# A change to a kernel

A Trainium2 kernel in raw Bass. Each change is traced through the code before it is run; then its result is given, and at the end why.

## The inputs

From the reference program:

~~~python
D_MODEL = 1024
BATCH = 1
SEQ = 512
DEPTH = 1
CHUNK = 64
Q_BLOCK = 128
EPS = 1e-6
POOL_WIDTH = D_MODEL // 4
POOL_WINDOWS = (2, 4, 8, 16)
POOL_GROUPS = len(POOL_WINDOWS)
POOL_GROUP = POOL_WIDTH // POOL_GROUPS
GLA_WIDTH = D_MODEL // 4
GLA_HEADS = 4
GLA_HEAD_DIM = GLA_WIDTH // GLA_HEADS
GLA_GATE_RANK = 16
GLA_TAU = 16.0
FOX_WIDTH = D_MODEL - POOL_WIDTH - GLA_WIDTH
FOX_HEAD_DIM = 64
FOX_HEADS = FOX_WIDTH // FOX_HEAD_DIM
D_FF = ((-(-8 * D_MODEL // 3)) + 255) // 256 * 256
IN_SIZES = (POOL_WIDTH,
            GLA_WIDTH, GLA_WIDTH, GLA_WIDTH, GLA_WIDTH,
            GLA_GATE_RANK,
            FOX_WIDTH, FOX_WIDTH, FOX_WIDTH,
            FOX_HEADS)
IN_WIDTH = sum(IN_SIZES)
MLA_HEADS = 8
MLA_NOPE = 64
MLA_ROPE = 32
MLA_V = 64
MLA_Q_RANK = 384
MLA_KV_RANK = 256
ROPE_BASE = 10000.0
MLA_WIDTH = MLA_HEADS * MLA_V
DSA_HEADS = 8
DSA_HEAD_DIM = 64
DSA_WIDTH = DSA_HEADS * DSA_HEAD_DIM
IDX_HEADS = 8
IDX_DIM = 32
TOPK_MAX = 256
REL_BUCKETS = 32
def setup_inputs(seed=0):
    out = dict(first_inputs(seed))
    for name, value in second_inputs(seed + 1).items():
        if name != "x":
            out[name + "_2"] = value
    return out
def setup_inputs(seed=0):
    import zlib
    import numpy as np
    out = dict(_drawn_inputs(seed))
    spreads = {}
    factors = {'ln1': 3.177,
     'b_a': 3.667,
     'gla_gn': 7.651,
     'ln2': 3.874,
     'norm_g_2': 4.293,
     'g_q_lat_2': 8.0,
     'g_kv_lat_2': 8.0}
    for name, (base, spread) in spreads.items():
        noise = np.random.default_rng([zlib.crc32(name.encode()), seed]).standard_normal(out[name].shape)
        drawn = base * np.exp(spread * noise) if base else spread * noise
        out[name] = __import__('jax').numpy.asarray(drawn.astype(out[name].dtype))
    for name, factor in factors.items():
        out[name] = (out[name] * factor).astype(out[name].dtype)
    return out
~~~

## The kernel

This version passes the check below. Parts that the changes do not touch are left out, as marked.

~~~python
from contextlib import ExitStack
import numpy as np
import concourse.bass as bass
from concourse import mybir
from concourse.alu_op_type import AluOpType as ALU
F32 = mybir.dt.float32
F32R = mybir.dt.float32r
BF16 = mybir.dt.bfloat16
ACT = mybir.ActivationFunctionType
AX = mybir.AxisListType.X
D = 1024
T = 512
# ... lines 13 to 41 left out
    def tick(self, *names):
        self.n += self.by
        for name in names:
            self.value[name] = self.n
        return self.sem, self.by
# ... lines 47 to 53 left out
    def wait_ge(self, *points):
        if self.counting:
            return
        need = {}
        for point in points:
            if point is None:
                continue
            signal, name = point
            value = signal.total if name is None else signal.value[name]
            if value > max(self.passed.get(id(signal), 0), need.get(id(signal), (0, 0))[1]):
                need[id(signal)] = signal, value
        for key, (signal, value) in need.items():
            self.passed[key] = value
            self.e.wait_ge(signal.sem, value)
# ... lines 68 to 73 left out
class Ring:
    def __init__(self, bufs):
        self.bufs, self.free, self.n = bufs, [None] * len(bufs), 0
    def ready(self, count=1):
        return all(self.free[(self.n + i) % len(self.bufs)] != "taken" for i in range(count))
    def take(self):
        i = self.n % len(self.bufs)
        self.n += 1
        free = self.free[i]
        assert free != "taken", "a buffer is taken before it was released"
        self.free[i] = "taken"
        return i, self.bufs[i], free
    def give(self, i, point):
        self.free[i] = point
# ... lines 88 to 109 left out
def f32(ap):
    return ap.bitcast(F32)
def turned_at(hl, kb):
    return 128 + 640 * kb if hl == 0 else 1920 - 768 * kb
def strided(t, first, step, n):
    a = t[:, first:first + 128]
    return bass.AP(tensor=a.tensor, offset=a.offset, ap=[a.ap[0], [step, n], [1, 128]])
def build(nc, wall, xT, vecs, wa, wp, relb, cf, cph, coh, cb, scratch, outT):
    plan = []
    ctx = ExitStack()
    with ctx:
        KB = 1024
        place = {"at": 16896}
        def at(name, shape, dt, off):
            return nc.alloc_sbuf_tensor_at(name, shape, dt, offset=off)
        def fixed(name, shape, dt=F32):
            size = int(np.prod(shape[1:])) * (2 if dt == BF16 else 4)
            t = at(name, shape, dt, place["at"])
            place["at"] += (size + 31) // 32 * 32
            return t
        X = fixed("X", [128, NK, T])
        HH = fixed("HH", [128, NK, T], F32R)
        HL = fixed("HL", [128, NK, T], F32R)
# ... lines 133 to 146 stand in the diff
        Rf_at = place["at"]
        Rf = fixed("Rf", [128, T])
        rtok = fixed("rtok", [128, 24])
        acc0 = fixed("acc0", [128, T])
        acc1_at = place["at"]
        acc = [acc0, fixed("acc1", [128, T])]
        sq_at = [place["at"], place["at"] + 4 * T]
        sqb = [fixed("sq0", [128, T]), fixed("sq1", [128, T])]
        tmp_at = place["at"]
        tmpb = [fixed("tmp0", [128, T]), fixed("tmp1", [128, T])]
        tmp_r = [at(f"tmp{i}_r", [128, T], F32R, tmp_at + 4 * T * i) for i in range(2)]
        small = fixed("small", [128, 32])
        wi = fixed("wi", [128, 4, 8])
        m8 = fixed("m8", [128, 8])
        sel = fixed("sel", [128, 8])
        w_sm = at("w_sm", [128, NK, 32], F32, acc1_at + KB)
        rbs = fixed("rbs", [32, 8])
        wa_sb = at("wa_sb", [128, 256], F32, Rf_at)
        wp_sb = at("wp_sb", [128, 2, 128], F32, Rf_at + KB)
        gmask = at("gmask", [128, 128], F32, acc1_at)
        gones = at("gones", [128, 128], F32, acc1_at + 512)
        R = (place["at"] + 511) // 512 * 512
        assert R + 94 * KB <= 229368, R + 94 * KB - 229368
        def sub(name, shape, dt, off):
            return at(name, shape, dt, R + int(off * KB))
        MH = sub("MH", [128, 8, T], F32R, 0)
        ML = sub("ML", [128, 8, T], F32R, 16)
        g_bc = [sub("g_bc", [128, T], F32, 8), sub("g_b2", [128, T], F32, 30)]
        g_e = [sub("g_e", [128, T], F32, 10), sub("g_e2", [128, T], F32, 26)]
        g_qi = sub("g_qi", [128, T], F32, 12)
        g_ki = sub("g_ki", [128, T], F32, 14)
        g_qe = [sub("g_qe", [128, T], F32, 72), sub("g_qe2", [128, T], F32, 24)]
        g_kh = sub("g_kh", [128, T], F32, 74)
        g_kt = sub("g_kt", [128, 4, 128], F32, 28)
        g_q = sub("g_q", [128, 2, T], F32, 32)
        g_k = sub("g_k", [128, 2, T], F32, 36)
        g_g = sub("g_g", [128, 2, T], F32, 40)
        g_v = sub("g_v", [128, 4, 256], F32, 44)
        f_st = [sub(f"f_st{i}", [128, 2, T], F32, o) for i, o in enumerate((84, 8, 32, 40))]
        f_v = sub("f_v", [128, 4, T], F32, 56)
        f_s1 = [[sub(f"f_s1{i}{hl}", [128, T], F32R, o) for hl, o in enumerate(os)] for i, os in
                enumerate(((36, 38), (44, 46)))]
        f_m1 = [[sub(f"f_m1{i}{hl}", [128, T], F32R, o) for hl, o in enumerate(os)] for i, os in
                enumerate(((76, 78), (80, 82)))]
        f_s2 = [[sub(f"f_s2{i}{hl}", [128, T], F32R, o) for hl, o in enumerate(os)] for i, os in
# ... lines 192 to 197 stand in the diff
        fw1 = sub("fw1", [128, T], F32, 4)
        fw2 = sub("fw2", [128, T], F32, 6)
        fw3 = sub("fw3", [128, T], F32, 92)
        parts = [sub(f"part{j}", [128, T], F32R, 16 + 2 * j) for j in range(3)]
        PT = sub("PT", [128, 2560], F32, 84)
        g_S = sub("g_S", [128, 8, 128], F32, 76)
        g_at = sub("g_at", [128, 2, 4, 128], F32, 80)
        icnt = sub("icnt", [128, 2, T], F32, 84)
        rset = sub("rset", [128, T], F32, 88)
        p_u = sub("p_u", [128, 2, 16 + T], F32, 48)
        p_a = [sub(f"p_a{i}", [128, 2, 16 + T], F32, 52.25 + 4.25 * i) for i in range(2)]
        smz = sub("smz", [128, T], F32, 90)
        GH = sub("GH", [128, FH, T], F32R, 0)
        GL = sub("GL", [128, FH, T], F32R, 22)
        fg = [sub(f"fg{i}", [128, T], F32, 44 + 2 * i) for i in range(3)]
        fs = [sub(f"fs{i}", [128, T], F32, 50 + 2 * i) for i in range(3)]
        fa = [sub(f"fa{i}", [128, T], F32, 56 + 2 * i) for i in range(3)]
        i_q = sub("i_q", [128, 2, T], F32, 0)
        i_s = sub("i_s", [128, T], F32, 4)
# ... lines 217 to 228 left out
        sq0, sq1 = (at(f"sq{i}_late", [128, T], F32R, o) for i, o in enumerate(sq_at))
# ... lines 230 to 239 left out
        a_k = [sub(f"a_k{i}", [128, T], F32, 54 + 4 * i) for i in range(4)]
        a_v = sub("a_v", [128, 4, T], F32, 68)
        a_half = [sub(f"a_h{i}", [128, T], F32, o) for i, o in enumerate((8, 10, 4, 6, 68, 70, 72, 74))]
        YBH = sub("YBH", [128, 4, T], F32R, 52)
        YBL = sub("YBL", [128, 4, T], F32R, 60)
        zb = [sub(f"zb{i}", [128, T], F32, 76 + 2 * i) for i in range(2)]
        Pc = [sub(f"Pc{i}", [128, T], F32, o) for i, o in enumerate((80, 82, 0))]
        g_late = [sub(f"g_late{i}", [128, T], F32, 80 + 2 * i) for i in range(4)]
        RQ = sub("RQ", [128, T], F32, 42)
        RK = sub("RK", [128, T], F32, 50)
        oh = sub("oh", [32, REL], F32, 36)
        brow = sub("brow", [8, REL], F32, 39)
        MGH = sub("MGH", [128, 8, T], F32R, 0)
        MGL = sub("MGL", [128, 8, T], F32R, 16)
        rows = nc.dram_tensor("rows", (8, REL), F32, kind="Internal").ap()
        bank = [ctx.enter_context(nc.psum_tensor(f"bank{i}", [128, 512], F32)) for i in range(8)]
        signals = []
        def signal(name, by=1):
            signals.append(Signal(ctx.enter_context(nc.semaphore(name)), by))
            return signals[-1]
# ... lines 260 to 265 stand in the diff
        keys_in = signal("keys_in", 16)
        copies_out = [signal(f"copies_out{h}", 16) for h in range(8)]
        bias_in = [signal(f"bias_in{i}", 16) for i in range(2)]
        y_out, y_out_a = signal("y_out", 16), signal("y_out_a", 16)
        w_first = signal("w_first", 16)
        w_hi, w_low_v, w_low_g = signal("w_hi"), signal("w_low_v"), signal("w_low_g")
        fill = signal("fill")
        hi, low = signal("hi"), signal("low")
        square, square_v, total_v, total_g = signal("square"), signal("square_v"), signal("total_v"), signal("total_g")
        dense, sums = signal("dense"), signal("sums")
        norm_a, norm_v = signal("norm_a"), signal("norm_v")
        out_v, out_a = signal("out_v"), signal("out_a")
        tanh, silu = signal("tanh"), signal("silu")
        forget_p, forget_a, forget_v = signal("forget_p"), signal("forget_a"), signal("forget_v")
        stack_a, stack_v = signal("stack_a"), signal("stack_v")
        bstack_a, bstack_v = signal("bstack_a"), signal("bstack_v")
        bstack_in = [signal(f"bstack_in{i}", 16) for i in range(3)]
        gla_p, gla_a, gla_v = signal("gla_p"), signal("gla_a"), signal("gla_v")
        pool_p, pool_a, pool_v, pool_g = signal("pool_p"), signal("pool_a"), signal("pool_v"), signal("pool_g")
        logits, turned, mixed = signal("logits"), signal("turned"), signal("mixed")
# ... lines 286 to 394 left out
        def norm(name, a, ready, r, n, at_eps=0, halves=None):
            i, b = column_sums(name, a, ready, halves)
            do("norm", name=name, r=r, n=n, b=b, bias=eps[:, at_eps:at_eps + 1])
            t_ring.give(i, norm_a(name + " ln"))
        def token_norm(name, of, r, at_c):
            i, t, free = tmp_ring.take()
            do("token_norm", name=name, of=of, r=r, at_c=at_c, t=t, free=free)
# ... lines 402 to 427 left out
        scaled("sm", smz[:, :], 1.0, norm=norm_a("n1"))(sm_b)
        s_ring.give(sm_i, out_v("sm"))
        for (name, _, dst, scale), b in zip(firsts, early):
            scaled(name, dst, scale, norm=norm_a("n1"))(b)
        do("ranks")
        d_ring.free = [out_v("pu0"), out_v("pu1")]
        y_ring.free = [out_v("gk0"), None]
# ... lines 435 to 444 left out
        def gla_pair(hp):
# ... lines 446 to 458 left out
            for hl in range(2):
                do("gla_cut", hp=hp, hl=hl, b=taken[hl][1])
                s_ring.give(taken[hl][0], gla_v(("att", hp, hl)))
                if hl == 0:
                    do("gla_kh", hp=hp, t4=t4)
                    tmp_ring.give(i, gla_v(("kh", hp)))
# ... lines 465 to 513 left out
        n1 = norm_a("n1")
# ... lines 515 to 727 left out
        def ffn_norm(between):
            (m1, _, free1), (m2, _, free2) = tmp_ring.take(), tmp_ring.take()
            halves = tmp_r[m1], tmp_r[m2]
            do("sums_halves", name="n2", a=acc[0], ready=total_v(("n2", 7)), hi=halves[0], lo=halves[1], free1=free1,
# ... lines 732 to 785 left out
        n3 = norm_a("n3")
        do("rel_in")
        e_ring = Ring([bank[6], bank[7], bank[0], bank[1]])
        e_ring.free = y_ring.free + d_ring.free
# ... lines 790 to 807 left out
        y_ring.free, d_ring.free = e_ring.free[0:2], e_ring.free[2:4]
# ... lines 809 to 945 left out
        i, b, free = t_ring.take()
# ... lines 947 to 949 left out
        is_ring.free = [s_ring.free[0], y_ring.free[0], s_ring.free[1], y_ring.free[1]]
        relu_ring = Ring(i_t)
        relu_ring.free = [None, None, istack_v(("q", 0)), istack_v(("q", 1))]
        weave(index_scores(), side, 1.0)
        s_ring.free, y_ring.free = is_ring.free[0::2], is_ring.free[1::2]
# ... lines 955 to 957 left out
        pc_ring.free = [None, None, idx_v((1, 7))]
# ... lines 959 to 1142 left out
        def split_low(u):
            return unit_low[u](u)
        def sync_program(q):
            e = q.e
            loads = [1]
            def load(u):
                while loads[0] <= min(u, NU - 1):
                    n = loads[0]
                    loads[0] += 1
                    if n >= NST:
                        q.wait_ge(split_low(n - NST))
                    e.dma_start(WS[:, n % NST, :], wall[n]).then_inc(*w_in[n % NST].tick(n))
            for kind, s in steps:
                if kind == "start":
                    e.dma_start(V[:, :], vecs).then_inc(*vecs_in.tick())
                    e.dma_start(WS[:, 0, 0:512], wall[0, :, 0:512]).then_inc(*w_first.tick())
                    for c in range(1, NK):
                        e.dma_start(X[:, c, :], xT[:, c, :]).then_inc(*x_in[c].tick())
                        if c == 1:
# ... lines 1162 to 1169 stand in the diff
                        q.wait_ge(fill("ranks"))
                        e.dma_start(wa_sb[32 * g:32 * g + 16, :], wa).then_inc(*consts_in.tick())
                    e.dma_start(wp_sb[:, :, :], wp).then_inc(*consts_in.tick())
                    e.dma_start(icnt[:, :, :], cph[:, 0:1024].rearrange("p (a n) -> p a n", a=2)).then_inc(
                        *consts_in.tick())
                    e.dma_start(rset[:, :], cph[:, 1024:1536]).then_inc(*consts_in.tick())
                elif kind == "split" or kind == "split_first" and s["half"]:
                    load(s.get("u", 0) + s.get("ahead", NST))
                elif kind == "rows":
                    for j in range(3):
                        q.wait_ge(forget_v(("part", j)))
                        e.dma_start(f_rows[8 * j:8 * j + 8, :], f32(parts[j][fr, :])).then_inc(*rows_in.tick())
                elif kind == "stack_rows":
                    i = s["i"]
                    for hl in range(2):
                        hd, o = 2 * s["p"] + hl, 64 - 64 * hl
                        q.wait_ge(rows_in(), fill(("stack", i, hl)), s["free"])
                        e.dma_start(f32(f_s2[i][hl][o + 3:o + 6, :]), f_rows[hd:hd + 17:8, :]).then_inc(
                            *stack_in[i][hl].tick())
# ... lines 1189 to 1211 left out
                elif kind == "rel_in":
# ... lines 1213 to 1216 left out
                    e.dma_start(RT[:, :], cf[:, 128:640]).then_inc(*rope_in.tick())
# ... lines 1218 to 1253 left out
        def tensor_program(q):
# ... lines 1255 to 1260 left out
            for kind, s in steps:
                if kind == "start":
                    q.wait_ge(fill("ones"))
                    for _ in range(10):
                        e.matmul(bank[2][:, 0:128], ones[:, :], ones[:, :], start=True, stop=True)
# ... lines 1266 to 1278 left out
                elif kind == "mm_firsts":
                    k = s["k"]
                    for t, b in zip(s["tiles"], s["b"]):
                        q.wait_ge(hi(("h1", k)), w_hi("first" if t < 4 else t // UT))
# ... lines 1283 to 1303 left out
                    b, cs = s["b"], slice(s["tb"] * 128, s["tb"] * 128 + 128)
                    for t, k in s["tiles"]:
                        wh, wl = weights(t, 256)
                        q.wait_ge(s["free"] if k == 0 else None, split_low(t // UT), low((s["x"], k)))
                        e.matmul(b[:, 0:256], xh[:, k, cs], wh, start=k == 0, stop=False)
                        e.matmul(b[:, 0:256], xh[:, k, cs], wl, start=False, stop=False)
                        m = e.matmul(b[:, 0:256], xl[:, k, cs], wh, start=False, stop=k == NK - 1)
                        if k == NK - 1:
                            ends = unit_ends([t0 for t0, _ in s["every"]], 2) if s["tb"] == 3 else []
                            m.then_inc(*dense.tick((s["name"], s["tb"]), *ends))
                elif kind == "mm_av":
                    cs = slice(s["tb"] * 128, s["tb"] * 128 + 128)
                    for t, c2, k in s["tiles"]:
                        wh, wl = weights(t, 256)
                        b = s["b"][:, 256 * c2:256 * c2 + 256]
                        q.wait_ge(s["free"], split_low(t // UT), low(("lk", k)))
                        e.matmul(b, LKH[:, k, cs], wh, start=k == 0, stop=False)
                        e.matmul(b, LKH[:, k, cs], wl, start=False, stop=False)
                        m = e.matmul(b, LKL[:, k, cs], wh, start=False, stop=k == 1)
                    ends = unit_ends([t0 for t0, _, _ in s["tiles"]], 2) if s["tb"] == 3 else []
# ... lines 1324 to 1330 stand in the diff
                            *sums.tick(s["name"]))
                    else:
                        q.wait_ge(s["ready"], s["free"], fill("ones"))
                        e.matmul(s["b"][:, :], ones[:, :], s["a"][:, :], start=True, stop=True).then_inc(
                            *sums.tick(s["name"]))
                elif kind == "gla_gate":
                    hp = s["hp"]
                    q.wait_ge(out_v("sm"), consts_in(), s["free"])
# ... lines 1339 to 1345 stand in the diff
                    m.then_inc(*gla_p.tick(("kt", s["hp"])))
                elif kind == "gla_att":
                    q.wait_ge(gla_v(("ki", s["hp"])), *s["free"])
                    for n in range(8):
                        o = slice(64 * (n % 2), 64 * (n % 2) + 64)
                        for hl in range(2):
                            r = slice(64 * hl, 64 * hl + 64)
                            m = e.matmul(s["b"][hl][o, 64 * (n // 2):64 * (n // 2) + 64], g_ki[r, 64 * n:64 * n + 64],
                                         g_qi[r, 64 * n:64 * n + 64], start=True, stop=True)
                    m.then_inc(*gla_p.tick(("att", s["hp"])))
                elif kind == "gla_kv":
                    hp = s["hp"]
                    q.wait_ge(gla_a(("kt", hp)), out_a(("gv", 3)), *s["free"])
                    for n4 in range(4):
                        for par in range(2):
                            r = slice(64 * par, 64 * par + 64)
                            m = e.matmul(s["b"][par][:, n4 * 128:n4 * 128 + 128], g_kt[r, n4, :],
                                         g_v[r, n4, hp * 128:hp * 128 + 128], start=True, stop=True)
                    m.then_inc(*gla_p.tick(("kv", hp)))
# ... lines 1365 to 1374 left out
                        m = e.matmul(b[:, 64 * n:64 * n + 64], g_S[:, n, :], g_qe[hp][:, 64 * n:64 * n + 64],
                                     start=False, stop=n == 7)
                    m.then_inc(*gla_p.tick(("y", hp)))
                elif kind == "gla_norm":
                    hp = s["hp"]
                    q.wait_ge(gla_a(("square", hp)), s["free_b2"])
                    e.matmul(s["b2"][:, :], gones[:, :], s["sq"][:, :], start=True, stop=True).then_inc(
                        *gla_p.tick(("sum", hp)))
                elif kind == "pool_out":
                    j = s["j"]
                    q.wait_ge(pool_v("end"), s["free"], consts_in())
                    e.matmul(s["b"][:, :], wp_sb[:, j, :], p_d[:, j, :], start=True, stop=True).then_inc(
                        *pool_p.tick(j))
                elif kind in ("logits_fox", "logits_mla", "logits_dsa"):
                    b, i, hl, u = s["b"], s["i"], s["hl"], s["u"]
                    n, hd = 128 * (i + 1), u[1]
                    qs = slice(i * 128, i * 128 + 128)
                    if kind == "logits_fox":
                        at_i = s["qk"]
# ... lines 1394 to 1411 stand in the diff
                    q.wait_ge(share(s["u"])(s["u"]), s["free"])
                    for kb in range(i + 1):
                        at_b = (kb if s["hl"] == 0 else i - kb) * 128
                        m = e.transpose(s["b"][:, at_b:at_b + 128], s["p"][:, kb * 128:kb * 128 + 128], ident[:, :])
                    m.then_inc(*turned.tick(s["u"]))
                elif kind == "mix":
                    a, p, b = s["a"], s["p_no"], s["b"]
                    v, v_in = {"fox": (f_v, f"fv{p // 2}"), "mla": (a_v, "av"), "dsa": (b_v, f"bv{p // 2}")}[a]
                    q.wait_ge(moved(s["u"]), out_a((v_in, 3)), s["free"])
                    for kb in range(4):
                        for hl in range(2):
                            at_pt, hd = turned_at(hl, kb), 2 * p + hl
                            m = e.matmul(b[64 * hl:64 * hl + 64, 128 * kb:512], v[:, kb, hd * 64:hd * 64 + 64],
                                         s["pt"][:, at_pt + 128 * kb:at_pt + 512], start=kb == 0, stop=kb == 3)
                    m.then_inc(*mixed.tick(s["u"]))
                elif kind == "bias_row":
                    c = s["c"]
                    q.wait_ge(rel_in(), s["free"])
                    e.matmul(s["b"][0:8, 0:320], rbs[:, :], oh[:, 320 * c:320 * c + 320], start=True,
                             stop=True).then_inc(*row_p.tick(c))
                elif kind == "index_weights":
                    q.wait_ge(out_v("is"), s["free"])
                    for tb in range(4):
                        m = e.transpose(s["b"][:, 8 * tb:8 * tb + 8], i_s[32:40, tb * 128:tb * 128 + 128],
                                        ident[32:40, 32:40])
# ... lines 1437 to 1456 left out
                elif kind == "last_sums":
                    q.wait_ge(total_v(("n4", 6)), *s["free"])
                    for h in range(2):
                        e.matmul(s["b"][h][:, 0:256], ones[:, :], acc[0][:, halves[h]], start=True, stop=False)
                elif kind == "last_sum":
                    q.wait_ge(last_a(("square", s["h"])))
                    e.matmul(s["b"][:, 0:256], ones[:, :], s["sq"][:, 0:256], start=False, stop=True).then_inc(
                        *sums.tick(("n4", s["h"])))
        def scalar_program(q):
            e = q.e
            for kind, s in steps:
# ... lines 1468 to 1478 left out
                elif kind == "halve_x":
                    c = s["c"]
                    q.wait_ge(x_in[c](), vecs_in())
                    e.activation(HH[:, c, :], X[:, c, :], ACT.Copy, scale=vec("ln1", c)).then_inc(*hi.tick(("h1", c)))
# ... lines 1483 to 1486 left out
                elif kind == "sums_halves":
                    q.wait_ge(s["ready"], s["free1"])
                    e.activation(s["hi"][:, :], s["a"][:, :], ACT.Copy).then_inc(*norm_a.tick(s["name"] + " hi"))
                elif kind == "norm":
                    name, r = s["name"], s["r"]
                    q.wait_ge(sums(name), fill("eps"), out_v(("up", 2 * FH - 1)) if name == "n3" else None)
                    e.activation(r[:, :], s["b"][:, :], ACT.Ln, scale=1.0 / s["n"], bias=s["bias"]).then_inc(
                        *norm_a.tick(name + " ln"))
                    q.wait_ge(norm_a(name + " ln"))
                    e.activation(r[:, :], r[:, :], ACT.Exp, scale=-0.5).then_inc(*norm_a.tick(name))
# ... lines 1497 to 1540 left out
                elif kind == "gla_qe":
                    q.wait_ge(gla_v(("last", s["hp"])))
                    e.activation(s["t4"][:, :], s["t4"][:, :], ACT.Exp, scale=1.0 / 16).then_inc(
                        *gla_a.tick(("kh", s["hp"])))
# ... lines 1545 to 1559 left out
                elif kind == "gla_out":
                    hp = s["hp"]
                    q.wait_ge(gla_v(("out", hp)), rows_in())
                    e.activation(MH[:, 2 + hp, :], g_q[:, hp, :], ACT.Copy).then_inc(*hi.tick(("mix", 2 + hp)))
                elif kind == "pool_out":
# ... lines 1565 to 1569 left out
                    e.activation(MH[:, j, :], s["t1"][:, :], ACT.Copy).then_inc(*hi.tick(("mix", j)))
# ... lines 1571 to 1589 left out
                elif kind == "take_y":
                    p, t1 = s["p_no"], s["t1"]
                    if s["a"] == "fox":
                        q.wait_ge(mixed(s["u"]), stack_v(("k", 3)))
                        e.activation(MH[:, 4 + p, :], s["y"][:, :], ACT.Copy).then_inc(*hi.tick(("mix", 4 + p)))
                    elif s["a"] == "mla":
                        q.wait_ge(gated_v(s["u"]), row_out())
                        e.activation(YAH[:, p, :], t1[:, :], ACT.Copy).then_inc(*hi.tick(("ya", p)))
                    else:
                        q.wait_ge(gated_v(s["u"]))
                        e.activation(YBH[:, p, :], t1[:, :], ACT.Copy).then_inc(*hi.tick(("yb", p)))
                elif kind == "halve_next":
# ... lines 1602 to 1605 left out
                    e.activation(HH[:, m, :], X[:, m, :], ACT.Copy, scale=scale).then_inc(*hi.tick((s["what"], m)))
# ... lines 1607 to 1610 left out
                elif kind == "ffn_up":
                    j, jj = s["j"], s["jj"]
                    q.wait_ge(gate_up(jj), dense(("down", 7, 0)) if s["half"] else None)
                    e.activation(GH[:, j, :], fa[jj % 3][:, :], ACT.Copy).then_inc(*hi.tick((f"gu{s['half']}", j)))
# ... lines 1615 to 1642 left out
                elif kind == "latent_high":
                    c, x = s["c"], s["x"]
                    q.wait_ge(out_v(s["name"]))
                    e.activation(HALVES[x][0][:, c, :], s["t"][:, :], ACT.Copy,
                                 scale=vec("g_kv_lat_2" if x == "lk" else "g_q_lat_2", c)).then_inc(*hi.tick((x, c)))
# ... lines 1648 to 1650 left out
                elif kind == "merge":
                    m = s["m"]
                    q.wait_ge(merge(m))
                    e.activation(MGH[:, m, :], s["q"][:, :], ACT.Copy, scale=0.5).then_inc(*hi.tick(("mg", m)))
# ... lines 1655 to 1670 left out
                elif kind == "last_sum":
                    h, r = s["h"], Rb[:, halves[s["h"]]]
                    q.wait_ge(sums(("n4", h)))
                    e.activation(r, s["b"][:, 0:256], ACT.Ln, scale=1.0 / D, bias=eps[:, 0:1]).then_inc(
                        *norm_a.tick(("n4 ln", h)))
                    q.wait_ge(norm_a(("n4 ln", h)))
                    e.activation(s["b"][:, 256:512], r, ACT.Exp, scale=-0.5).then_inc(*norm_a.tick(("n4", h)))
                    q.wait_ge(norm_a(("n4", h)))
                    e.activation(r, r, ACT.Exp, scale=-0.5).then_inc(*norm_a.tick(("n4 copy", h)))
        def vector_program(q):
            e = q.e
            for kind, s in steps:
# ... lines 1683 to 1695 left out
                    q.wait_ge(w_hi(0 if s["half"] else "first"))
                    e.tensor_tensor(WL[:, 0, cs], WS[:, 0, cs], f32(WH[:, 0, cs]), ALU.subtract).then_inc(
                        *w_low_v.tick(0 if s["half"] else "first"))
                elif kind == "halve_x":
                    c = s["c"]
                    q.wait_ge(hi(("h1", c)))
                    e.scalar_tensor_tensor(HL[:, c, :], X[:, c, :], vec("ln1", c), f32(HH[:, c, :]), ALU.mult,
                                           ALU.subtract).then_inc(*low.tick(("h1", c)))
                elif kind == "square" and s["line"] is total_v:
                    a, (what, m) = acc[0], s["key"]
                    q.wait_ge(square(s["key"]))
                    if m == 0:
                        e.tensor_copy(a[:, :], s["s"][:, :]).then_inc(*total_v.tick(s["key"]))
                    else:
                        q.wait_ge(total_v((what, m - 1)))
                        e.tensor_tensor(a[:, :], a[:, :], s["s"][:, :], ALU.add).then_inc(*total_v.tick(s["key"]))
                elif kind == "sums_halves":
                    q.wait_ge(norm_a(s["name"] + " hi"), s["free2"])
                    e.tensor_tensor(s["lo"][:, :], s["a"][:, :], f32(s["hi"][:, :]), ALU.subtract).then_inc(
# ... lines 1715 to 1721 stand in the diff
                                               op0=ALU.mult, op1=ALU.add, accum_out=rtok[:, c0 + tb:c0 + tb + 1]).then_inc(
                            *norm_v.tick(s["name"] if tb == 3 else (s["name"], tb)))
                elif kind == "square_wide":
                    m = s["m"]
                    q.wait_ge(out_v(("down", m, 1)), norm_v("wide"), s["free"])
                    e.scalar_tensor_tensor(s["s"][:, :], X[:, m, :], rtok[:, 16 + m:17 + m], X[:, m, :], ALU.mult,
                                           ALU.mult).then_inc(*square_v.tick(m))
                elif kind == "scaled":
                    q.wait_ge(dense(s["name"]), s["norm"], *(s["free"] or []))
                    e.scalar_tensor_tensor(s["dst"], s["b"][:, :], s["k"], Rb[:, :], ALU.mult, ALU.mult).then_inc(
                        *out_v.tick(s["name"]))
                elif kind == "swish":
                    q.wait_ge(tanh(s["name"]))
                    e.scalar_tensor_tensor(s["z"], s["t"][:, :], 1.0, s["z"], ALU.add, ALU.mult).then_inc(
                        *silu.tick(s["name"]))
                elif kind == "forget":
                    bf = V[fr, VEC["b_f"][0]:VEC["b_f"][0] + 1]
                    w1, w2 = fw1[fr, :], fw2[fr, :]
                    q.wait_ge(forget_a("abs"))
# ... lines 1741 to 1747 stand in the diff
                    q.wait_ge(forget_v("min"), forget_a("ln"))
                    e.tensor_tensor(w2, w2, w1, ALU.subtract).then_inc(*forget_v.tick("log"))
                    q.wait_ge(forget_v("log"), fill("w3"))
                    e.tensor_tensor_scan(F[fr, :], fw3[fr, :], w2, 0.0, ALU.mult, ALU.add).then_inc(*forget_v.tick("sum"))
                    for j in range(3):
                        q.wait_ge(forget_v(("rest", j - 1)) if j else forget_v("sum"))
                        e.tensor_copy(parts[j][fr, :], F[fr, :]).then_inc(*forget_v.tick(("part", j)))
                        if j < 2:
                            q.wait_ge(forget_v(("part", j)))
                            e.tensor_tensor(F[fr, :], F[fr, :], f32(parts[j][fr, :]), ALU.subtract).then_inc(
                                *forget_v.tick(("rest", j)))
                elif kind == "stack_low":
                    i, hl, what, st = s["i"], s["hl"], s["what"], f_st[s["p"]]
                    hd, r, o = 2 * s["p"] + hl, slice(64 * hl, 64 * hl + 64), slice(64 - 64 * hl, 128 - 64 * hl)
                    q.wait_ge(stack_a((what, hd)), s["free"])
                    if what == "q":
                        e.tensor_tensor(f_s1[i][hl][o, :], st[r, 0, :], f32(f_s1[i][hl][r, :]),
                                        ALU.subtract).then_inc(*stack_v.tick((what, hd)))
                    else:
# ... lines 1767 to 1773 left out
                elif kind == "gla_scan":
# ... lines 1775 to 1777 left out
                    q.wait_ge(gla_v(("log", hp)), consts_in())
# ... lines 1779 to 1804 left out
                elif kind == "gla_kh":
                    hp = s["hp"]
                    q.wait_ge(gla_a(("kh", hp)), gla_p(("kt", 0)) if hp else None)
                    e.tensor_tensor(g_kh[:, :], g_k[:, hp, :], s["t4"][:, :], ALU.mult).then_inc(
                        *gla_v.tick(("kh", hp)))
                elif kind == "gla_cut":
                    hp, hl = s["hp"], s["hl"]
                    q.wait_ge(gla_p(("att", hp)), fill("g_at"))
# ... lines 1813 to 1821 left out
                elif kind == "gla_kv":
                    hp = s["hp"]
                    for n in range(7):
                        for hl in range(2):
# ... lines 1826 to 1828 left out
                            q.wait_ge(gla_p(("kv", hp)), gla_v(("S", hp, n - 1, 1)) if n else fill("g_S"),
# ... lines 1830 to 1843 left out
                elif kind == "gla_out":
# ... lines 1845 to 1848 left out
                    q.wait_ge(hi(("mix", 2 + hp)))
                    e.tensor_tensor(ML[:, 2 + hp, :], o, f32(MH[:, 2 + hp, :]), ALU.subtract).then_inc(
                        *low.tick(("mix", 2 + hp)))
                elif kind == "pool_mean":
                    step = s["step"]
                    j, r, total = step // 2, slice(64 * (step % 2), 64 * (step % 2) + 64), p_a[step % 2]
                    q.wait_ge(pool_g(("sum", step)), consts_in())
# ... lines 1856 to 1862 left out
                elif kind == "pool_out":
                    j = s["j"]
                    q.wait_ge(hi(("mix", j)), rows_in())
# ... lines 1866 to 1890 left out
                elif kind == "take_y":
                    p, t1 = s["p_no"], s["t1"]
                    if s["a"] == "fox":
                        q.wait_ge(hi(("mix", 4 + p)))
                        e.tensor_tensor(ML[:, 4 + p, :], s["y"][:, :], f32(MH[:, 4 + p, :]), ALU.subtract).then_inc(
                            *low.tick(("mix", 4 + p)))
                    else:
# ... lines 1898 to 1900 left out
                        q.wait_ge(hi(key))
# ... lines 1902 to 1907 left out
                elif kind == "halve_next":
                    m = s["m"]
                    scale = vec("ln2", m) if s["what"] == "h2" else rtok[:, 8 + m:9 + m]
                    q.wait_ge(hi((s["what"], m)))
                    e.scalar_tensor_tensor(HL[:, m, :], X[:, m, :], scale, f32(HH[:, m, :]), ALU.mult,
                                           ALU.subtract).then_inc(*low.tick((s["what"], m)))
                elif kind == "ffn_gate":
                    jj = s["jj"]
                    g = fg[jj % 3]
                    q.wait_ge(dense(("gate", jj)), norm_a("n2"), gate_up(jj - 3) if jj >= 3 else None)
# ... lines 1918 to 1922 left out
                elif kind == "ffn_up":
# ... lines 1924 to 1927 left out
                    q.wait_ge(hi((f"gu{half}", j)))
# ... lines 1929 to 1996 left out
                elif kind == "latent_low":
                    c, x = s["c"], s["x"]
                    xh, xl = HALVES[x]
                    q.wait_ge(hi((x, c)))
                    e.scalar_tensor_tensor(xl[:, c, :], s["t"][:, :], vec("g_kv_lat_2" if x == "lk" else "g_q_lat_2", c),
                                           f32(xh[:, c, :]), ALU.mult, ALU.subtract).then_inc(*low.tick((x, c)))
                elif kind == "rope_q":
                    q.wait_ge(norm_a("lq"))
                    e.tensor_tensor(RQ[64:128, :], RQ[64:128, :], RT[64:128, :], ALU.mult).then_inc(*norm_v.tick("lq"))
                elif kind == "mla_k":
                    r = slice(64 * s["hl"], 64 * s["hl"] + 64)
                    q.wait_ge(dense(f"uk{s['p']}"), norm_a("lk"), s["free"])
# ... lines 2009 to 2021 left out
                elif kind == "merge":
                    m = s["m"]
                    q.wait_ge(hi(("mg", m)))
                    e.scalar_tensor_tensor(MGL[:, m, :], s["q"][:, :], 0.5, f32(MGH[:, m, :]), ALU.mult,
                                           ALU.subtract).then_inc(*low.tick(("mg", m)))
                    q.wait_ge(norm_a("n3f"))
                    e.scalar_tensor_tensor(X[:, m, :], X[:, m, :], vec("ln_f", m), Rf[:, :], ALU.mult,
                                           ALU.mult).then_inc(*last_v.tick(("x", m)))
                elif kind == "last_add":
                    h = s["h"]
                    q.wait_ge(dense(("out", 7, h)), last_v(("x", 7)))
                    e.tensor_tensor(X[:, 7, halves[h]], X[:, 7, halves[h]], s["b"][:, 0:256], ALU.add).then_inc(
                        *out_v.tick(("out", 7, h)))
                elif kind == "last_scale":
                    h, cs = s["h"], halves[s["h"]]
                    for m in s["ms"]:
                        q.wait_ge(norm_a(("n4", h)), out_v(("out", m)) if m < 7 else out_v(("out", 7, h)))
                        e.scalar_tensor_tensor(X[:, m, cs], X[:, m, cs], vec("final_g_2", m), s["b"][:, 256:512], ALU.mult,
                                               ALU.mult).then_inc(*last_v.tick((m, h)))
        def gpsimd_program(q):
            e = q.e
            before = [None]
            def tick(signal, *names):
                before[0] = signal(names[0])
                return signal.tick(*names)
            for kind, s in steps:
                if kind == "start":
# ... lines 2049 to 2056 stand in the diff
                    q.wait_ge(before[0])
                    e.memset(wa_sb[:, :], 0.0).then_inc(*tick(fill, "ranks"))
                    q.wait_ge(before[0])
                    e.memset(g_S[:, :, :], 0.0).then_inc(*tick(fill, "g_S"))
                    q.wait_ge(before[0])
# ... lines 2062 to 2067 stand in the diff
                        for c in range(4):
                            cs = slice(256 * c, 256 * c + 256)
                            q.wait_ge(before[0], w_hi(u))
                            e.tensor_tensor(WL[:, u % NW, cs], WS[:, u % NST, cs], f32(WH[:, u % NW, cs]),
                                            ALU.subtract).then_inc(*tick(w_low_g, u if c == 3 else (u, c)))
                elif kind in ("stack_fill", "stack_fill_late"):
                    for i, hl in ((1, 1),) if kind == "stack_fill_late" else ((0, 0), (0, 1), (1, 0)):
                        o = 64 - 64 * hl
                        q.wait_ge(before[0], gla_p(("y", 1)) if (i, hl) == (1, 1) else pool_v("end"))
                        e.memset(f32(f_s2[i][hl][o:o + 64, :]), 0.0).then_inc(*tick(fill, ("zero q", i, hl)))
                        q.wait_ge(before[0])
                        e.memset(f32(f_m2[i][hl][o:o + 64, :]), 0.0).then_inc(*tick(fill, ("zero k", i, hl)))
                        q.wait_ge(before[0])
                        e.memset(f32(f_s2[i][hl][o:o + 6, :]), -1.0).then_inc(*tick(fill, ("minus", i, hl)))
                        q.wait_ge(before[0])
                        e.memset(f32(f_m2[i][hl][o:o + 6, :]), 1.0).then_inc(*tick(fill, ("stack", i, hl)))
                elif kind == "pool_sums":
                    for n, b in enumerate((p_u, *p_a)):
                        q.wait_ge(before[0])
                        e.memset(b[:, :, 0:16], 0.0).then_inc(*tick(pool_g, ("zero", n)))
                    src, w = p_u, 1
                    for step in range(4):
                        dst = p_a[step % 2]
                        own = slice(step // 2, 2)
                        for c in range(2):
                            cs, back = slice(16 + 256 * c, 272 + 256 * c), slice(16 + 256 * c - w, 272 + 256 * c - w)
                            q.wait_ge(before[0], out_v("pu1"), pool_g(("sum", step - 1)) if step else pool_g(("zero", 2)))
# ... lines 2095 to 2098 left out
                elif kind == "square_wide" or kind == "square" and s["line"] is total_g:
                    what, m = s["key"] if kind == "square" else ("n3", s["m"])
                    a = acc[1] if what in ("n3", "lk") else acc[0]
                    q.wait_ge(before[0], square(s["key"]) if kind == "square" else square_v(m))
                    if m == 0:
                        e.tensor_copy(a[:, :], s["s"][:, :]).then_inc(*tick(total_g, (what, m)))
                    else:
                        q.wait_ge(before[0], total_g((what, m - 1)))
                        e.tensor_tensor(a[:, :], a[:, :], s["s"][:, :], ALU.add).then_inc(*tick(total_g, (what, m)))
                elif kind == "ffn_up":
                    jj = s["jj"]
                    a = fa[jj % 3]
                    q.wait_ge(before[0], out_v(("up", jj)))
                    e.tensor_tensor(a[:, :], a[:, :], fg[jj % 3][:, :], ALU.mult).then_inc(*tick(gate_up, jj))
                elif kind == "merge":
                    m, h = s["m"], s["q"]
                    q.wait_ge(before[0], out_v(("ogb", m)))
                    e.tensor_tensor(h[:, :], a_half[m][:, :], h[:, :], ALU.add).then_inc(*tick(merge, m))
                elif kind == "mask_bias":
                    hd, i = s["hd"], s["i"]
                    n = 128 * (i + 1)
                    q.wait_ge(before[0], bias_in[hd % 2](hd), topk(("mask", i)), s["free"])
                    e.tensor_tensor(s["dst"][:, :], s["t"][:, 512 - n:512], nmask[:, OFF[i]:OFF[i] + n], ALU.add).then_inc(
                        *tick(masked, (hd, i)))
                elif kind == "last_scale_g":
                    h, cs = s["h"], halves[s["h"]]
                    for m in s["ms"]:
                        q.wait_ge(before[0], norm_a(("n4 copy", h)), last_a(("weighted", m)))
# ... lines 2127 to 2148 left out
def rope_table():
# ... lines 2150 to 2153 left out
    out = np.ones((128, T), np.float32)
# ... lines 2155 to 2165 left out
def constants():
    p = np.arange(128)
    cf = np.zeros((128, 896), np.float32)
    cf[:, 0:128] = np.eye(128, dtype=np.float32)
    cf[:, 128:640] = rope_table()
    keep = (p % 64)[:, None] <= np.arange(64)[None, :]
    cf[:, 640:704] = np.where(keep, np.float32(3.0e38), np.float32(0))
    cf[:, 704:768] = np.where(keep, np.float32(-3.0e38), np.float32(0))
    cf[:, 768:896] = (p[:, None] // 64 == p[None, :] // 64)
# ... lines 2175 to 2185 left out
    cb = np.zeros((128, 3, 128), np.float32)
    cb[:, 0] = np.eye(128)
    cb[:, 1] = np.where(p[None, :] <= p[:, None], 0.0, -BIG)
    cb[:, 2] = np.where(p[None, :] // 64 <= p[:, None] // 64, 0.0, -BIG)
    return cf, cph, coh, cb.astype(_mybir.dt.np(_mybir.dt.bfloat16))
def kernel(**inputs):
# ... lines 2192 to 2207 left out
    cf = give("cf", (128, 896), F32)
    cph = give("cph", (128, 1536), F32)
    coh = give("coh", (32, REL), F32)
    cb = give("cb", (128, 3, 128), BF16)
    scratch = nc.dram_tensor("scratch", (8, 128, REL), F32, kind="Internal").ap()
    outT = nc.dram_tensor("outT", (128, NK, T), F32, kind="ExternalOutput").ap()
    plan = build(nc, wall, xT, vecs, wa, wp, relb, cf, cph, coh, cb, scratch, outT)
# ... lines 2215 to 2226 left out
    for name, (at, n) in VEC.items():
        g = a[name].reshape(-1)
        if name == "b_f":
            v[32:40, at] = g
        else:
            v[:, at:at + n] = g.reshape(n, 128).T
# ... lines 2233 to 2240 left out
    arrays["cf"], arrays["cph"], arrays["coh"], arrays["cb"] = constants()
# ... lines 2242 to 2244 left out
~~~

## The check

Each version is built for the chip and then run in the instruction-level simulator with its race detector on. The run must end, and the outputs must be finite and agree with the reference within bounds. A version can fail by a data race, a semaphore race, a deadlock, NaN or inf, wrong values, a read of memory that it has not written, or a refusal by the build. The simulator fills memory that was never written with NaN and refuses most reads of bytes that still belong to an earlier tile.

## Change 1, to the kernel above

~~~diff
--- before.py
+++ after.py
@@ -133,14 +133,16 @@
         WS = fixed("WS", [128, NST, UT * 128])
         WH = fixed("WH", [128, NW, UT * 128], F32R)
         WL = fixed("WL", [128, NW, UT * 128], F32R)
-        ident = fixed("ident", [128, 128])
+        marks_at = place["at"]
+        marks = fixed("marks", [128, 3, 128], F32R)
+        ident = at("ident", [128, 128], F32, marks_at)
         RT_at = place["at"]
         RT = fixed("RT", [128, T])
         bias_2 = at("bias_2", [128, 384], F32, RT_at)
         f_rows = at("f_rows", [24, T], F32, RT_at)
-        identb = fixed("identb", [128, 3, 128], BF16)
+        ones_at = place["at"]
         ones = fixed("ones", [128, 128])
-        ones_r = fixed("ones_r", [128, 128], F32R)
+        ones_r = at("ones_r", [128, 128], F32R, ones_at)
         V = fixed("V", [128, NVEC])
         eps = fixed("eps", [128, 2])
         Rb = fixed("Rb", [128, T])
@@ -192,6 +194,7 @@
                 enumerate(((48, 52), (64, 72)))]
         f_m2 = [[sub(f"f_m2{i}{hl}", [128, T], F32R, o) for hl, o in enumerate(os)] for i, os in
                 enumerate(((50, 54), (66, 74)))]
+        marks_b = sub("marks_b", [128, 3, 128], BF16, 0)
         p_d = sub("p_d", [128, 2, T], F32, 68)
         Pb = [sub(f"Pb{i}", [128, T], F32, 68 + 2 * i) for i in range(2)]
         F = sub("F", [128, T], F32, 22)
@@ -260,6 +263,7 @@
         x_in = [signal(f"x_in{c}", 16) for c in range(NK)]
         w_in = [signal(f"w_in{k}", 16) for k in range(NST)]
         vecs_in, consts_in, rel_in = signal("vecs_in", 16), signal("consts_in", 16), signal("rel_in", 16)
+        marks_in = signal("marks_in", 16)
         rows_in, stack_in = signal("rows_in", 16), [[signal(f"stack_in{i}{hl}", 16) for hl in range(2)] for i in range(2)]
         rope_in, row_out = signal("rope_in", 16), signal("row_out", 16)
         index_in = [signal(f"index_in{j}", 16) for j in range(2)]
@@ -1162,8 +1166,7 @@
                             e.dma_start(WS[:, 0, 512:1024], wall[0, :, 512:1024]).then_inc(*w_in[0].tick(0))
                         elif c in (2, 4):
                             load(c // 2)
-                    e.dma_start(ident[:, :], cf[:, 0:128]).then_inc(*consts_in.tick())
-                    e.dma_start(identb[:, :, :], cb).then_inc(*consts_in.tick())
+                    e.dma_start(marks_b[:, :, :], cb).then_inc(*marks_in.tick())
                     e.dma_start(gmask[:, :], cf[:, 640:768]).then_inc(*consts_in.tick())
                     e.dma_start(gones[:, :], cf[:, 768:896]).then_inc(*consts_in.tick())
                     for g in range(4):
@@ -1324,7 +1327,7 @@
                     m.then_inc(*dense.tick(("av", s["tb"]), *ends))
                 elif kind == "sums":
                     if s["halves"]:
-                        q.wait_ge(norm_a(s["name"] + " hi"), s["free"], fill("ones_r"))
+                        q.wait_ge(norm_a(s["name"] + " hi"), s["free"], fill("ones"))
                         e.matmul(s["b"][:, :], ones_r[:, :], s["halves"][0][:, :], start=True, stop=False)
                         q.wait_ge(norm_v(s["name"] + " lo"))
                         e.matmul(s["b"][:, :], ones_r[:, :], s["halves"][1][:, :], start=False, stop=True).then_inc(
@@ -1339,7 +1342,7 @@
                     e.matmul(s["b"][:, :], wa_sb[:, hp * 128:hp * 128 + 128], smz[:, :], start=True,
                              stop=True).then_inc(*gla_p.tick(("gate", hp)))
                 elif kind == "gla_turn":
-                    q.wait_ge(gla_v(("kh", s["hp"])), s["free"], consts_in())
+                    q.wait_ge(gla_v(("kh", s["hp"])), s["free"], fill("marks"))
                     for tb in range(4):
                         cs = slice(tb * 128, tb * 128 + 128)
                         m = e.transpose(s["b"][:, cs], g_kh[:, cs], ident[:, :])
@@ -1394,18 +1397,18 @@
                         q.wait_ge(stack_v(("k", hd)), stack_in[at_i][hl](hd // 2), s["free"])
                         e.matmul(b[:, 0:n], f_s1[at_i][hl][:, qs], f_m1[at_i][hl][:, 0:n], start=True, stop=False)
                         e.matmul(b[:, 0:n], f_s2[at_i][hl][:, qs], f_m2[at_i][hl][:, 0:n], start=False, stop=False)
-                        m = e.matmul(b[:, qs], identb[:, 0, :], identb[:, 1, :], start=False, stop=True)
+                        m = e.matmul(b[:, qs], marks[:, 0, :], marks[:, 1, :], start=False, stop=True)
                     elif kind == "logits_mla":
                         q.wait_ge(out_v(f"uq{hd}"), rope("end"), keys_in(), s["free"])
                         e.matmul(b[:, 0:n], s["qk"][0][:, qs], s["qk"][1][:, 0:n], start=True, stop=False)
-                        m = e.matmul(b[:, qs], identb[:, 0, :], identb[:, 2, :], start=False, stop=True)
+                        m = e.matmul(b[:, qs], marks[:, 0, :], marks[:, 2, :], start=False, stop=True)
                     else:
                         at_i = s["qk"]
                         q.wait_ge(bstack_v(("k", hd)), bstack_in[at_i](hd), s["free"])
                         e.matmul(b[:, 0:n], b_s1[at_i][:, qs], b_m1[at_i][:, 0:n], start=True, stop=False)
                         m = e.matmul(b[:, 0:n], b_s1[at_i][:, qs], b_m2[at_i][:, 0:n], start=False, stop=i > 0)
                         if i == 0:
-                            m = e.matmul(b[:, qs], identb[:, 0, :], identb[:, 2, :], start=False, stop=True)
+                            m = e.matmul(b[:, qs], marks[:, 0, :], marks[:, 2, :], start=False, stop=True)
                     m.then_inc(*logits.tick(u))
                 elif kind == "turn":
                     i = s["i"]
@@ -1715,7 +1718,7 @@
                         *norm_v.tick(s["name"] + " lo"))
                 elif kind == "token_norm":
                     r, t, c0 = s["r"], s["t"], s["at_c"]
-                    q.wait_ge(norm_a(s["of"]), consts_in(), s["free"])
+                    q.wait_ge(norm_a(s["of"]), fill("marks"), s["free"])
                     for tb in range(4):
                         cs = slice(tb * 128, tb * 128 + 128)
                         e.tensor_tensor_reduce(out=t[:, cs], in0=r[:, cs], in1=ident[:, :], scale=1.0, scalar=0.0,
@@ -1741,7 +1744,7 @@
                     e.tensor_scalar(w2, s["b"][fr, :], bf, 0.0, ALU.add, ALU.min).then_inc(*forget_v.tick("min"))
                 elif kind == "ranks":
                     ranks = ident[:, :].rearrange("p (g c) -> p c g", c=32)[:, 16:24, :]
-                    q.wait_ge(consts_in())
+                    q.wait_ge(fill("marks"))
                     e.tensor_reduce(sel[:, :], ranks, AX, ALU.add).then_inc(*forget_v.tick("sel"))
                 elif kind == "forget_sum":
                     w1, w2 = fw1[fr, :], fw2[fr, :]
@@ -2049,8 +2052,6 @@
                     q.wait_ge(before[0])
                     e.memset(ones[:, :], 1.0).then_inc(*tick(fill, "ones"))
                     q.wait_ge(before[0])
-                    e.tensor_copy(ones_r[:, :], ones[:, :]).then_inc(*tick(fill, "ones_r"))
-                    q.wait_ge(before[0])
                     e.memset(eps[:, 0:1], EPS).then_inc(*tick(fill, "eps 1"))
                     q.wait_ge(before[0])
                     e.memset(eps[:, 1:2], EPS * EPS).then_inc(*tick(fill, "eps"))
@@ -2062,6 +2063,8 @@
                     e.memset(g_at[:, :, :, :], 0.0).then_inc(*tick(fill, "g_at"))
                     q.wait_ge(before[0])
                     e.memset(fw3[fr, :], 1.0).then_inc(*tick(fill, "w3"))
+                    q.wait_ge(before[0], marks_in())
+                    e.tensor_copy(marks[:, :, :], marks_b[:, :, :]).then_inc(*tick(fill, "marks"))
                 elif kind == "split":
                     u = s["u"]
                     if unit_low[u] is w_low_g:
~~~

### Trace

1. The hunks, in order.
- - Allocation: `ident` stops having bytes of its own. `marks` [128,3,128] F32R is new, and `ident` is an F32 alias at `marks_at`. `identb` is gone, and `ones_r` becomes an F32R alias at `ones_at`.
- `marks_b` [128,3,128] BF16 is new at R+0.
- The DMA semaphore `marks_in` is new.
- Sync start: the `ident` and `identb` DMAs on `consts_in` go, and one DMA `cb` → `marks_b` on `marks_in` comes.
- Tensor `sums`: waits `fill("ones")` in place of `fill("ones_r")`.
- `gla_turn`, `token_norm`, `ranks`: wait `fill("marks")` in place of `consts_in()`.
- Three `logits_*` mask matmuls: `marks` in place of `identb`.
- GpSimd start: the `ones_r` copy is removed, and a last `tensor_copy(marks, marks_b)` ticks `fill` "marks".

2. Space. Removed per partition: `ident` 512, `identb` 768 and `ones_r` 512, together 1792 bytes. Added: `marks`, 3·128·4 = 1536. The fixed area shrinks by 256 bytes, so R stays or falls by 512 and the assert on `R + 94 * KB` still holds. `marks_b` takes R+0 to R+768, inside the 94 KiB.

3. Is `ident` still the identity? `ident` covers `marks_at` to +512 bytes, which is `marks[:, 0, :]`. `cb[:, 0] = np.eye(128)`, and 0 and 1 pass exactly from bf16 to float32r. Planes 1 and 2 hold 0 or `-BIG` as already rounded to bf16, the same numbers `identb` held. The values are unchanged.

4. Who writes the bytes, under which name? The only writer is GpSimd's `e.tensor_copy(marks[:, :, :], marks_b[:, :, :])`, under the name `marks`. The transposes and VectorE read them as `ident`. The kernel places tensors at fixed addresses, so both names cover the same bytes, and those bytes are written before any ordered read. An F32 reading of float32r bytes gives the stored number, as `f32(WH[...])` relies on. GpSimd reads and writes SBUF only here, and the removed line `tensor_copy(ones_r, ones)` was also a GpSimd copy into F32R, so the destination form is one the build took.

5. The fill chain and cycles. Each GpSimd fill waits `before[0]`, so ticks land in sequence. Removing "ones_r" removes its wait as well, and `eps 1` now follows "ones". One tick goes and one comes, and the names resolve through `signal.value`. "marks" needs `marks_in` = 16, from a single DMA on its own semaphore. On sync that DMA is issued before `q.wait_ge(fill("ranks"))`, and "ranks" (the `wa_sb` memset) comes earlier in the chain than "marks". Sync therefore issues that DMA before any of its waits that depend on "marks", and no cycle forms. `consts_in()` waits for `signal.total`, which drops by 32 together with the two DMAs.

6. Readers of `ident` and `marks`.
- VectorE `ranks` and `token_norm` wait `fill("marks")` directly.
- `gla_turn` waits for it on TensorE. A wait holds the sequencer, so every later TensorE instruction is issued after it.
- `turn`, `index_weights` and the `logits_*` matmuls have no such wait of their own, and they had no `consts_in` wait before either.
- `do("ranks")` comes right after the first `scaled` steps, and VectorE passes `fill("marks")` there. `logits_fox` waits `stack_v(("k", hd))`, a VectorE tick. The plan lines that place those stack steps are left out, but they follow the projection that `ranks` sits at the head of. The later MLA and DSA logits inherit the order.

7. What did the dropped `consts_in()` waits also cover? Other readers keep their own printed waits: `gla_gate`, `pool_out`, `gla_scan` and `pool_mean`. `gla_norm` reads `gones` without one, but `gla_gate` has passed `consts_in()` on TensorE before it. `gla_cut` reads `gmask` after `gla_scan` has passed it on VectorE. A write into `acc[1]`, under which `gmask` and `gones` sit, belongs to n3 or later, far behind those waits, and the first write into `Rf`, under which `wa_sb` and `wp_sb` sit, comes after `gla_gate` and `pool_out`. The cover is intact.

8. Does anything at R+0..768 collide with `marks_b`? `MH[:, 0, :]` starts at R+0, as do `GH`, `i_q`, `Pc[2]` and `MGH`. `MH[:, 0, :]` is written by ScalarE `pool_out`, after `pool_p`, which waits `pool_v("end")`, which follows `pool_g(("sum", step))`. GpSimd `pool_sums` opens with `q.wait_ge(before[0])`, and that chain includes the "marks" copy. The read of `marks_b` therefore completes before MH is written. Some `sub` lines (two at 192 to 197 and those at 217 to 239) are not printed. The printed start-time writes `g_S` (76), `g_at` (80), `fw3` (92), `icnt` (84) and `rset` (88) lie elsewhere.

9. `ones_r` as an alias. The wait `fill("ones")` orders `memset(ones, 1.0)` before `e.matmul(s["b"][:, :], ones_r[:, :], s["halves"][0][:, :], ...)`, so no race arises. The value 1.0 is exact in any format. The open question is the producer's dtype: the stationary operand is float32r, and its only writer is an F32 memset under the name `ones`. The old code spent a copy and 512 bytes to make `ones_r` through an F32R write, which suggests a rule that float32r operands come from a rounding write. The Trainium skill does not say that such a rule exists. The printed code gives a test. `e.memset(f32(f_s2[i][hl][o:o + 6, :]), -1.0)`, the matching memsets of `f_m2`, and the DMA into `f32(f_s2...)` all write with F32 type, and `logits_fox` feeds both tensors to a float32r matmul. An F32 memset feeding a float32r operand is therefore built already. The one difference is that here it goes through a second tensor name.

10. The mask matmul in float32r. Both operands are F32R [128,128], and the output is `b[:, qs]`, 128 columns on 128 partitions, with `start=False`. For i = 0, n = 128, so the preceding `f_s1`/`f_m1` float32r matmul has the same shape. For i = 3, `qs` = 384:512 lies inside 0:512, whose written-bits the `start=True` matmul set, so the mask accumulates. The product of the identity and a bf16-representable mask is exact.

11. Weighing. Space shrinks, values are equal, the semaphores count correctly and there is no cycle. The riskiest new access is the DMA and copy at R+0 under `MH`, closed by `q.wait_ge(before[0], marks_in())` together with the `before[0]` wait that opens `pool_sums`. The residual risks are a build objection to the aliased float32r `ones_r` or to the bf16 → float32r copy, and an unprinted tensor at R+0. No printed line produces either. The version is expected to pass.

Verdict before the run: it passes the check (chance of passing: 77 in 100).

### Result

The version read memory that it had not written, or went out of bounds.

~~~text
RuntimeError: Attempt to read data for sbuf tensor ident_56 (id: 13) accessed memory that's potentially conflicting with
  - marks_55 (line 124, 
~~~

## Trying a fix

The message says that a read of `ident_56` (id 13) touches bytes which conflict with `marks_55`; it is cut after "line 124,". Change 1 placed `ident` at `marks_at`, over plane 0 of `marks`. GpSimd writes those bytes only through `marks`; `ranks`, `token_norm` and the transposes read them through the separate tensor `ident`. The waits order the accesses, but the bytes still belong to `marks`, so step 4 of the trace is where the argument fails. `ones_r` repeats the slip: its bytes are written by the memset of `ones`. A repair that keeps the shared bytes has to give one tensor several typed views, as `f32(WH[...])` does. Views made at the allocations cover every reader, printed or not; adding writes under the second names would merely move ownership away from the other readers.

~~~diff
--- before.py
+++ after.py
@@ -134,14 +134,12 @@
         WH = fixed("WH", [128, NW, UT * 128], F32R)
         WL = fixed("WL", [128, NW, UT * 128], F32R)
-        marks_at = place["at"]
         marks = fixed("marks", [128, 3, 128], F32R)
-        ident = at("ident", [128, 128], F32, marks_at)
+        ident = f32(marks[:, 0, :])
         RT_at = place["at"]
         RT = fixed("RT", [128, T])
         bias_2 = at("bias_2", [128, 384], F32, RT_at)
         f_rows = at("f_rows", [24, T], F32, RT_at)
-        ones_at = place["at"]
-        ones = fixed("ones", [128, 128])
-        ones_r = at("ones_r", [128, 128], F32R, ones_at)
+        ones_r = fixed("ones_r", [128, 128], F32R)
+        ones = f32(ones_r[:, :])
         V = fixed("V", [128, NVEC])
         eps = fixed("eps", [128, 2])
~~~

Writes and reads now name one tensor: `marks` for the identity and masks, `ones_r` for the ones. Addresses, byte totals, semaphore counts and values stay as in change 1. `ranks` already slices a rearranged access pattern, so slicing the views should build, and F32 memsets of float32r tensors occur in `f_s2`. The remaining risks are a left-out use that needs a tensor handle, an unprinted early user of R+0, and a first `turn` without its own wait. They weigh little. Chance of passing: 85 in 100.

The patched version passed the check.

The run confirms that the checker accepts `ident` and `ones` as views of `marks` and `ones_r`; the patched version was not run on a chip. The patch only quiets the check: addresses, values, instructions and waits are those of change 1. It gives up no overlap and no part of the change. The two aliases were repaired together, and the message names only `ident`, so the fault at `ones_r` is not proven.

## Why change 1 failed

The rule comes from the check's description and the message: the simulator refuses most reads under one tensor of bytes that belong to another, whatever semaphores order them. Before the change `ident` was filled by its own DMA and `ones_r` by its own `tensor_copy`. By the code only the checker objects, since `fill("marks")` orders the copy before `ranks`, `token_norm` and `gla_turn`; neither version was run on a chip.

The trace in hindsight. Step 4 asked the right question and closed it wrongly: "both names cover the same bytes, and those bytes are written before any ordered read." The words hold for addresses and order, but not for the tensor that owns the bytes. Its support, `f32(WH[...])`, is `ap.bitcast(F32)` on one tensor, while `at()` calls `nc.alloc_sbuf_tensor_at` and makes a new one. Listing the writers of `ident` by name gives none after the DMA is removed.

Step 9 saw "a second tensor name" for `ones_r` but tested only the dtype, against `f32(f_s2[i][hl]...)`, again a bitcast. Step 11 ranked it as a build risk, called the DMA and copy at R+0 the riskiest new access, and left the `ident` alias out of its risks, so its expectation of a pass was false. The patched version keeps neither alias.

Step 8 calls `sub` lines at 192 to 197 unprinted, though they stand in the diff's context. The sums of steps 2 and 5 (1792, 1536, 256, 32) hold.

To carry over. When a change places a new tensor with `alloc_sbuf_tensor_at` over another tensor's bytes, find, for each read under either name, the tensor under which those bytes were last written. If it is the other tensor, as it is here for `ident`, a name with no writer, this simulator refuses most such reads, whereas a `bitcast` view of the written tensor is accepted.
